# Gated convolution and spatial-mixing transformer block, prompt and sample tokens

A Trainium2 kernel in raw Bass for eight cores, and a series of changes to it. Each change is traced through the code, then its result is given.

Each of eight cores runs one transformer block over 2048 prompt rows in two passes of 1024, and the second pass adds 16 sample rows. A small scheduler, `Prog`, appends every instruction to one of five engine queues; tokens kept per named resource (`last_write`, `readers`) give the semaphore waits. Weights stream through an eight-slot ring by DMAs on the pool queue, and a slot is loaded again only after `release` of its item. `TileNorm` norms are scaled into `xnb` buffers and transposed into `xn`, by the PE and a PSUM bank or by a DMA. The eight PSUM banks are handed out by number or by rotation, and the resource `("ps", b)` orders their users.

## The inputs

The reference program's inputs, by name, type and shape, before any split over the cores:

~~~text
x_prompt: float32 [8, 2048, 1024]
x_sample: float32 [128, 1, 1024]
p_prompt: float32 [1, 8, 2048, 256]
p_sample: float32 [1, 128, 1, 256]
state_conv_a: float32 [1, 128, 2, 1024]
state_conv_ffn: float32 [1, 128, 2, 5632]
g_mix: float32 [1, 1024]
w_in: float32 [1, 1024, 7168]
w_conv_a: float32 [1, 3, 1024]
w_out_a: float32 [1, 1024, 1024]
g_v: float32 [1, 1024]
w_spatial: float32 [1, 8, 128, 128]
b_spatial: float32 [1, 8, 128]
w_out_b: float32 [1, 1024, 1024]
w_o: float32 [1, 1024, 1024]
g_ffn: float32 [1, 1024]
w_up: float32 [1, 1024, 5632]
w_conv_ffn: float32 [1, 3, 5632]
w_down: float32 [1, 2816, 1024]
g_ple: float32 [1, 1024]
w_ple_gate: float32 [1, 1024, 1024]
w_ple: float32 [1, 256, 1024]
g_final: float32 [1024]
~~~

## The kernel

This version passes the check below. Parts that the changes do not touch are left out, as marked.

~~~python
import contextlib
import itertools
import numpy as np
import concourse.bass as bass
import concourse.mybir as mybir
from concourse.bass_utils import run_bass_kernel_spmd
F32 = mybir.dt.float32
BF16 = mybir.dt.bfloat16
AF = mybir.ActivationFunctionType
ALU = mybir.AluOpType
D = 1024
SEQ = 2048
NS = 16
DFF = 2816
NIN = 7168
PD = 256
EPS = 1e-6
NCORES = 8
TT = 1040
WB = 1044
NCST = 128 + 56 + 132 + 8
def slab_items():
# ... lines 23 to 44 left out
ITEMS = slab_items()
ITEM_W = {"w256": 256, "w512": 512, "ple": 1024}
ITEM_OFF = list(itertools.accumulate([128 * nk * ITEM_W[kind] for kind, _, _, nk, _ in ITEMS], initial=0))
NWPK = ITEM_OFF[-1]
class Prog:
    ENGS = ("pe", "act", "dve", "pool", "sp")
    def __init__(self):
        self.ops = {e: [] for e in self.ENGS}
        self.ticket = {e: 0 for e in self.ENGS}
        self.pending = {e: False for e in self.ENGS}
        self.last_write = {}
        self.readers = {}
        self.known = {e: {} for e in self.ENGS}
        self.dma_count = {}
# ... lines 59 to 83 left out
    def _register(self, tok, reads, writes):
        for r in reads:
            d = self.readers.setdefault(r, {})
            if d.get(tok[0], 0) < tok[1]:
                d[tok[0]] = tok[1]
        for w in writes:
            self.last_write[w] = tok
            self.readers[w] = {}
    @staticmethod
    def _flat(seq):
        out = []
        for x in seq:
            if isinstance(x, list):
                out.extend(x)
            else:
                out.append(x)
        return out
    def op(self, eng, fn, reads=(), writes=(), signal=True):
        reads = self._flat(reads); writes = self._flat(writes)
        waits = self._deps(eng, reads, writes)
        if signal:
            self.ticket[eng] += 1
            tok = (eng, self.ticket[eng])
            self.pending[eng] = False
        else:
            tok = (eng, self.ticket[eng] + 1)
            self.pending[eng] = True
        self.ops[eng].append((fn, waits, ("eng", eng) if signal else None))
        self._register(tok, reads, writes)
        return tok
    def dma(self, eng, fn, sem, reads=(), writes=(), tok_override=None):
        reads = self._flat(reads); writes = self._flat(writes)
        waits = self._deps(eng, reads, writes)
        self.dma_count[sem] = self.dma_count.get(sem, 0) + 1
        tok = tok_override or (sem, 16 * self.dma_count[sem])
        self.ops[eng].append((fn, waits, ("dma", sem)))
        self._register(tok, reads, writes)
        return tok
    def final_wait(self, eng, toks):
        deps = {}
        for k, v in toks:
            deps[k] = max(deps.get(k, 0), v)
        self.ops[eng].append((None, list(deps.items()), None))
    def sem_names(self):
        names = set(self.ENGS)
        names.update(self.dma_count.keys())
        return sorted(names)
# ... lines 131 to 151 left out
class Rot:
    def __init__(self, items):
        self.items = items
        self.i = 0
        self.held = set()
    def get(self, hold=False):
        while True:
            q = self.i % len(self.items)
            self.i += 1
            if q not in self.held:
                break
        if hold:
            self.held.add(q)
        return self.items[q]
    def free(self, res):
        self.held = {q for q in self.held if self.items[q][1] != res}
def bc_mid(ap, reps):
    p = [list(x) for x in ap.ap]
    return bass.AP(ap.tensor, ap.offset, [p[0], [0, reps], p[1]])
def bc_last(ap, reps):
    p = [list(x) for x in ap.ap]
    return bass.AP(ap.tensor, ap.offset, [p[0], p[1], [0, reps]])
def build_program():
    nc = bass.Bass("TRN2", target_bir_lowering=False)
    P = Prog()
    def din(name, shape):
        return nc.dram_tensor(name, list(shape), F32, kind="ExternalInput").ap()
    def dout(name, shape):
        return nc.dram_tensor(name, list(shape), F32, kind="ExternalOutput").ap()
# ... lines 181 to 192 left out
    with es:
        def sb(name, shape, dt):
            return es.enter_context(nc.sbuf_tensor("s_" + name, list(shape), dt))
# ... lines 196 to 233 left out
        PS = es.enter_context(nc.psum_tensor("pq", [128, 4096], F32))
        wideR = Rot([(wides[i], [("wd", i, 0), ("wd", i, 1)]) for i in range(8)])
        xnbR = Rot([(xnbs[i], ("xnb", i)) for i in range(6)])
        class PsRot:
            def __init__(self):
                self.i = 0
                self.held = set()
            def get(self, n=1, hold=False):
                for d in range(16):
                    s = (self.i + d) % 8
                    if s + n <= 8 and not any(b in self.held for b in range(s, s + n)):
                        break
                else:
                    raise RuntimeError("no psum banks")
                self.i = (s + n) % 8
                if hold:
                    self.held.update(range(s, s + n))
                return PS[:, s * 512:(s + n) * 512], [("ps", b) for b in range(s, s + n)]
            def free(self, res):
                for r in res:
                    self.held.discard(r[1])
            def at(self, s, n=1):
                return PS[:, s * 512:(s + n) * 512], [("ps", b) for b in range(s, s + n)]
        psR = PsRot()
        tp_ctr = [0]
        def tp_bank():
            tp_ctr[0] += 1
            return psR.at(6 + tp_ctr[0] % 2)
        stat_ctr = [0]
        def stat():
            i = stat_ctr[0]
            stat_ctr[0] += 1
            assert i < 96
            return i
        def gcols(gi):
            return cols1[:, gi * 8:gi * 8 + 8]
        def wca(tap, j):
            return cols1[:, 32 + tap * 8 + j: 32 + tap * 8 + j + 1]
        def wcf(tap, c):
            return wcfT[:, tap * 44 + c: tap * 44 + c + 1]
        def MM(out, lhsT, rhs, start, stop, reads, writes, signal):
            P.op("pe", lambda e: e.matmul(out, lhsT=lhsT, rhs=rhs, start=start, stop=stop),
                 reads=reads, writes=writes, signal=signal)
        def TP(out, in_, ident, reads, writes, signal):
            P.op("pe", lambda e: e.transpose(out=out, in_=in_, identity=ident), reads=reads, writes=writes, signal=signal)
        def ACTV(out, in_, func, reads, writes, **kw):
            P.op("act", lambda e: e.activation(out=out, in_=in_, func=func, **kw), reads=reads, writes=writes)
        def ACP(out, in_, reads, writes):
            P.op("act", lambda e: e.copy(out=out, in_=in_), reads=reads, writes=writes)
        def TTT(eng, out, in0, in1, op, reads, writes):
            P.op(eng, lambda e: e.tensor_tensor(out=out, in0=in0, in1=in1, op=op), reads=reads, writes=writes)
        def STT(out, in0, scalar, in1, op0, op1, reads, writes):
            P.op("dve", lambda e: e.scalar_tensor_tensor(out=out, in0=in0, scalar=scalar, in1=in1, op0=op0, op1=op1),
                 reads=reads, writes=writes)
        def CPY(eng, out, in_, reads, writes):
            P.op(eng, lambda e: e.tensor_copy(out=out, in_=in_), reads=reads, writes=writes)
        outs_tok = []
        def store(dst, src, sem, src_res):
            outs_tok.append(P.dma("sp", (lambda e: e.dma_start(out=dst, in_=src)), sem, reads=[src_res]))
        def sem_of(res):
            return "st%d" % res[0][1]
        all_items = ITEMS + ITEMS
        NIT = len(all_items)
        class Ring:
            def __init__(self):
                self.next_load = 0
                self.limit = 1
                self.slot_ptr = 0
                self.occupant = [None] * 8
                self.released = set()
                self.item_slot = {}
            def _try_load(self):
                i = self.next_load
                if i >= NIT or i >= self.limit:
                    return False
                kind, w, k0, nk, c0 = all_items[i]
                ns = 2 if kind == "w512" else 1
                s = self.slot_ptr
                if ns == 2 and s % 2 == 1:
                    s = (s + 1) % 8
                for q in range(ns):
                    occ = self.occupant[(s + q) % 8]
                    if occ is not None and occ not in self.released:
                        return False
                width = ITEM_W[kind]
                flat = ring[:, s:s + ns, :].rearrange("p a b -> p (a b)")
                land = flat[:, 0:nk * width]
                dst = land.rearrange("p (k n) -> p k n", k=nk)
                o = ITEM_OFF[i % len(ITEMS)]
                wsrc = wpk_d[o:o + 128 * nk * width].rearrange("(p l) -> p l", p=128)
                res = [("ring", (s + q) % 8) for q in range(ns)]
                P.dma("pool", (lambda e: e.dma_start(out=land, in_=wsrc)), f"wr{s}", writes=res)
                for q in range(ns):
                    self.occupant[(s + q) % 8] = i
                self.item_slot[i] = (dst, res)
                self.slot_ptr = (s + ns) % 8
                self.next_load += 1
                return True
            def prefetch(self):
                while self._try_load():
                    pass
            def release(self, i):
                self.released.add(i)
                self.prefetch()
        R = Ring()
        item_ctr = [0]
        def next_item():
            i = item_ctr[0]
            item_ctr[0] += 1
            R.prefetch()
            assert i in R.item_slot, (i, R.next_load)
            dst, res = R.item_slot[i]
            return i, dst, res
        def load(dst, src, sem, writes, eng="sp", reads=()):
            P.dma(eng, (lambda e: e.dma_start(out=dst, in_=src)), sem, reads=reads, writes=writes)
        def load_h(pss, t, after=()):
            r0 = pss * 1024 + t * 128
            P.dma("sp", (lambda e: e.dma_start(out=h[:, t, :], in_=x_d[r0:r0 + 128, :])), f"xh{t}", reads=after, writes=[("h", t)])
        def load_xst(t):
            r0 = 1024 + t * 128
            P.dma("sp", (lambda e: e.dma_start(out=xst[t], in_=x_d[r0:r0 + 128, :])), f"xq{t}",
                  reads=["R1busy"], writes=[("xst", t)])
        load(cst[:, :], cst_d[:, :], "ldcst", ["cst"], eng="act")
        load_h(0, 0)
        load_h(0, 1)
        P.op("pool", lambda e: e.memset(mhalf[:], -0.5), writes=["mhalf"])
        P.op("pool", lambda e: e.memset(epsc[:, 0:1], EPS), writes=["epsc"])
        P.op("pool", lambda e: e.memset(epsc[:, 1:2], 4.0 * EPS), writes=["epsc"])
        R.prefetch()
        v0r = R.item_slot[0][1]
        for t, after in ((2, [("h", 0)]), (3, v0r), (4, [("h", 1)] + v0r), (5, [("h", 2)]), (6, [("h", 3)]), (7, [("h", 4)])):
            load_h(0, t, after)
        P.op("pool", lambda e: e.memset(ones[:], 1.0 / 1024.0), writes=["ones"])
        P.op("pool", lambda e: e.memset(carry_a[:], 0.0), writes=[("carry_a", j) for j in range(8)])
        ACTV(st_r[:, 95:96], mhalf[:, 0:1], AF.Gelu_apprx_tanh, ["mhalf"], [("rr", 95)])
        CPY("dve", idb[:], idf, ["cst"], ["idb"])
        def load_gain(g):
            load(gbc[:], g.partition_broadcast(128), "ldg", ["gbc"])
        def setup_loads():
            rd = [("vn", 7)]
            load(gbc[:], g_v.partition_broadcast(128), "ldg", ["gbc"], reads=rd)
            stg = [wideR.get(hold=True) for _ in range(2)]
            load(stg[0][0][:, 0:1024], w_spatial[:, :], "ldws", [stg[0][1]])
            load(stg[1][0][:, 0:128], tri_d[:, :], "ldtri", [stg[1][1]])
            load(bbcw[:, :], b_spatial.rearrange("j t -> (j t)").partition_broadcast(128), "ldbb", ["bbc"])
            load(saT[:].rearrange("p s r j -> p (s r j)"), sa_d[:, :], "ldsa", ["saT"])
            load(sfT[:].rearrange("p s r c -> p (s r c)"), sf_d[:, :], "ldsf", ["sfT"])
            load(hs[:].rearrange("p k s -> p (k s)"), xs_d[:, :], "ldxs", ["hs"])
            load(gfbc[:], g_final.partition_broadcast(128), "ldgf", ["gfbc"])
            return stg
        def setup_spatial(stg):
            (ws, wsr), (tr, trr) = stg
            TTT("dve", WsT[:], ws[:, 0:1024].rearrange("p (j t) -> p j t", j=8), bc_mid(tr[:, 0:128], 8), ALU.mult, [wsr, trr], ["WsT"])
            for j in range(8):
                P.op("dve", lambda e, j=j: e.tensor_scalar_mul(out=Ds[:, j, :], in0=idf[0:16, 0:16], scalar1=w00[0:16, j:j + 1]),
                     reads=["cst"], writes=["Ds"])
            wideR.free(wsr)
            wideR.free(trr)
        def sumsq(src, reads, junk, junk_res, rows, scale=1.0 / 32.0):
            si = stat()
            ACTV(junk, src, AF.Square, reads, [junk_res, ("ss", si)], scale=scale, accum_out=st_ss[0:rows, si:si + 1])
            return si
        def rstd_col(si, rows, e4=0):
            ss = st_ss[0:rows, si:si + 1]
            TTT("pool", ss, ss, epsc[0:rows, e4:e4 + 1], ALU.add, [("ss", si), "epsc"], [("ss", si)])
            TTT("pool", st_r[0:rows, si:si + 1], ss, mhalf[0:rows, 0:1], ALU.pow, [("ss", si), "mhalf"], [("rr", si)])
        class TileNorm:
            def __init__(self, src, src_res, rows, col0, tile, gi, dma=True, junk=None, eng="dve"):
                self.src, self.src_res, self.rows, self.col0, self.tile, self.gi = src, src_res, rows, col0, tile, gi
                self.dma, self.junk, self.eng = dma, junk, eng
                self.xb = None
            def take(self):
                if self.xb is None:
                    self.xb, self.xbr = xnbR.get(hold=True)
            def sq(self):
                if self.junk is None:
                    self.take()
                    junk, jres = self.xb, self.xbr
                else:
                    junk, jres = self.junk
                self.si = sumsq(self.src, [self.src_res], junk[0:self.rows, 0:D], jres, self.rows)
                rstd_col(self.si, self.rows, 1 if self.gi else 0)
            def scale(self):
                self.take()
                out, r = self.xb[0:self.rows, :], st_r[0:self.rows, self.si:self.si + 1]
                rd = [self.src_res, ("rr", self.si)]
                if self.dma:
                    STT(out, self.src, r, gbc[0:self.rows, :], ALU.mult, ALU.mult, rd + ["gbc"], [self.xbr])
                    dst = xn[:, :, self.col0:self.col0 + self.rows]
                    P.dma("sp", lambda e: e.dma_start_transpose(out=dst, in_=out), f"tr{self.tile}", reads=[self.xbr], writes=[("xn", self.tile)])
                    xnbR.free(self.xbr)
                elif self.eng == "act":
                    ACTV(out, self.src, AF.Identity, rd, [self.xbr], scale=r)
                else:
                    P.op("dve", lambda e: e.tensor_scalar_mul(out=out, in0=self.src, scalar1=r), reads=rd, writes=[self.xbr])
            def tp(self, bank=None):
                pz, pzr = bank if bank is not None else tp_bank()
                pzb = pz.bitcast(BF16)
                r = self.rows
                for k in range(8):
                    TP(pzb[:, k * r:(k + 1) * r], self.xb[0:r, k * 128:(k + 1) * 128], idb[0:r, 0:r], [self.xbr, "idb"], pzr, k == 7)
                TTT("dve", xn[:, :, self.col0:self.col0 + r], pzb[:, 0:8 * r].rearrange("p (k t) -> p k t", k=8),
                    bc_last(gcols(self.gi), r), ALU.mult, pzr + ["cst"], [("xn", self.tile)])
                xnbR.free(self.xbr)
        class Pipe:
            def __init__(self):
                self.q = []
                self.unscaled = []
            def push(self, tn):
                tn.sq()
                self.scale()
                self.unscaled.append(tn)
                if not tn.dma:
                    self.q.append(tn)
            def scale(self):
                while self.unscaled:
                    self.unscaled.pop(0).scale()
            def pop_tp(self, bank=None):
                self.q.pop(0).tp(bank)
        def xtiles(c0, n):
            return [("xn", t) for t in range(c0 // 128, (c0 + n - 1) // 128 + 1)]
        def proj(pt, ptr, wv, wres, u, src, src_res, c0, n):
            for k in range(8):
                MM(pt[:, 0:n], wv[:, k, u * 128:(u + 1) * 128], src[:, k, c0:c0 + n], k == 0, k == 7, wres + src_res, ptr, k == 7)
        def sample_sq():
            sq, sqr = xnbR.get()
            sq3 = sq[:, 0:8 * NS].rearrange("p (k s) -> p k s", k=8)
            ACTV(sq3, hs[:, :, :], AF.Square, ["hs"], [sqr])
            return sq3, sqr
# ... lines 463 to 471 left out
            def finish():
                TTT("dve", t3, hs[:, :, :], bc_mid(rsS[:, 1, :], 8), ALU.mult, ["hs", "rsS1"], [wdr])
                dst, dst_res = (t3, [wdr]) if out is None else out
                TTT("dve", dst, t3, bc_last(gcols(gi), NS), ALU.mult, [wdr, "cst"], dst_res)
                wideR.free(wdr)
                return wd, wdr
            return finish
        pipeA = Pipe()
        def A_push(pss, t):
            if pss == 0:
                pipeA.push(TileNorm(h[:, t, :], ("h", t), 128, t * 128, t, 0, dma=False))
            else:
                pipeA.push(TileNorm(xst[t], ("xst", t), 128, t * 128, t, 0, dma=False, eng="act"))
        vit = {}
        v_si = {}
        b_ctr = [0]
        def B_mm(pss, half, t):
            if half not in vit:
                vit[half] = next_item()
            _, wv, wres = vit[half]
            rows = NS if t == 8 else 128
            pz, pzr = psR.at(b_ctr[0] % 6)
            b_ctr[0] += 1
            for k in range(8):
                MM(pz[0:rows, :], xn[:, k, t * 128:t * 128 + rows], wv[:, k, :], k == 0, k == 7, wres + [("xn", t)], pzr, k == 7)
            ACTV(vn3[0:rows, t, half * 512:(half + 1) * 512], pz[0:rows, :], AF.Gelu_apprx_tanh, pzr, [("vn", t)])
            if half == 1:
                jk, jkr = xnbR.get()
                v_si[t] = sumsq(vn3[0:rows, t, :], [("vn", t)], jk[0:rows, :], jkr, rows)
                rstd_col(v_si[t], rows)
        def V_norm(pss, t):
            rows = NS if t == 8 else 128
            si = v_si[t]
            if pss == 1 and t >= 7:
                ob, obr = wideR.get()
                STT(ob[0:rows, 0:D], vn3[0:rows, t, :], st_r[0:rows, si:si + 1], gbc[0:rows, :], ALU.mult, ALU.mult,
                    [("vn", t), ("rr", si), "gbc"], [obr])
                store(cv_d[:, :] if t == 7 else cvs_d[:, :], ob[0:rows, 0:D], sem_of(obr), obr)
            STT(vn3[0:rows, t, :], vn3[0:rows, t, :], st_r[0:rows, si:si + 1], gbc[0:rows, :], ALU.mult, ALU.mult,
                [("vn", t), ("rr", si), "gbc"], [("vn", t)])
        heads = []
        for t in range(8):
            jk, jkr = wideR.get()
            heads.append(TileNorm(h[:, t, :], ("h", t), 128, t * 128, t, 0, dma=False, junk=(jk[:, 0:512].bitcast(BF16), jkr)))
            heads[t].sq()
            if t == 5:
                R.limit = 2
                R.prefetch()
        R.limit = NIT
        R.prefetch()
        heads[0].scale()
        heads[1].scale()
        heads[0].tp()
        heads[1].tp()
        heads[2].scale()
        for t in range(8):
            B_mm(0, 0, t)
            if t + 3 < 8:
                heads[t + 3].scale()
            if t + 2 < 8:
                heads[t + 2].tp()
        stg = setup_loads()
        for t in range(8):
            B_mm(0, 1, t)
        for half in range(2):
            R.release(vit.pop(half)[0])
        for pss in range(2):
            samp = pss == 1
            if samp:
                blocks = [(0, 347), (347, 347), (694, 346)]
            else:
                blocks = [(0, 512), (512, 512)]
            NB = len(blocks)
            ntile = 9 if samp else 8
            vjobs = [8] * (ntile - 8) + list(range(8))
            for jp in range(4):
# ... lines 548 to 550 left out
                for u in range(2):
                    j = jp * 2 + u
                    tx, txr = wideR.get(); cx, cxr = wideR.get()
                    if pss == 0:
                        P.op("pool", lambda e, cx=cx: e.memset(cx[:, 0:2], 0.0), writes=[cxr])
                    else:
                        CPY("pool", cx[:, 0:2], carry_a[:, :, j], [("carry_a", j)], [cxr])
                    for bi, (c0, n) in enumerate(blocks):
                        pX, pXr = psR.get()
                        proj(pX, pXr, wx, wxr, u, xn, xtiles(c0, n), c0, n)
                        ACP(tx[:, c0:c0 + n], pX[:, 0:n], pXr, [txr])
                    for bi, (c0, n) in enumerate(blocks):
                        pC, pCr = psR.get()
                        proj(pC, pCr, wc, wcr, u, xn, xtiles(c0, n), c0, n)
                        TTT("dve", cx[:, 2 + c0:2 + c0 + n], pC[:, 0:n], tx[:, c0:c0 + n], ALU.mult, pCr + [txr], [cxr])
# ... lines 566 to 608 left out
                def wv(o, n):
                    return bc_last(o, n)
# ... lines 611 to 696 left out
            def up_mm(pp, ppr, wv_, wvr, u, q):
                proj(pp[:, q * 512:(q + 1) * 512], [ppr[q]], wv_, wvr, u, xn, xtiles(q * 512, 512), q * 512, 512)
            def up_conv(pp, ppr, cc):
                acc, accr = wideR.get()
                a = acc[:, 0:1024]
                ACTV(a, pp, AF.Identity, ppr + ["cst"], [accr], scale=wcf(2, cc))
                ACP(carry_f[:, :, cc], pp[:, 1022:1024], ppr + (["corr"] if pss == 1 else []), [("carry_f", cc)])
                STT(a[:, 1:1024], pp[:, 0:1023], wcf(1, cc), a[:, 1:1024], ALU.mult, ALU.add,
                    ppr + [accr, "cst", ("carry_f", cc)], [accr])
                STT(a[:, 2:1024], pp[:, 0:1022], wcf(0, cc), a[:, 2:1024], ALU.mult, ALU.add, ppr + [accr, "cst"], [accr])
                if pss == 1:
                    TTT("dve", a[:, 0:2], a[:, 0:2], corr[:, cc, :], ALU.add, [accr, "corr"], [accr])
                return a, accr
            def up_gate(c, fa, fb):
                def run():
                    ACTV(fa[0], fa[0], AF.Gelu_apprx_tanh, [fa[1]], [fa[1]])
                    TTT("pool", act[:, c, 0:1024], fa[0], fb[0], ALU.mult, [fa[1], fb[1]], [("act", c)])
                return run
            def up_sample(c, wa, war, wb, wbr, u):
                pz, pzr = psR.at(6)
                proj(pz, pzr, wa, war, u, xn, [("xn", 8)], 1024, NS)
                proj(pz[:, NS:2 * NS], pzr, wb, wbr, u, xn, [("xn", 8)], 1024, NS)
                o = sfT[:, 0, 1, c:c + 1]
                dst = bass.AP(o.tensor, o.offset, [[NS * 2 * 44, 128], [22, 2], [88, NS]])
                ACP(dst, pz[:, 0:2 * NS].rearrange("p (a s) -> p a s", a=2), pzr + ["sfT"], [("sfTo", c), ("sfTo", c + 22)])
            npair = 3 if samp else 4
            pair_ctr = [0]
            def new_pair():
                q = pair_ctr[0] % npair
                pair_ctr[0] += 1
                return psR.at(2 * q, 2)
            for cp in range(11):
# ... lines 729 to 742 left out
                for o in order:
                    if o == "T6":
                        pipe.pop_tp(psR.at(6 if samp else 7))
                    elif o == "T7":
                        pipe.pop_tp(psR.at(7 if samp else 5))
                    elif o in ("S0", "S1"):
                        u = int(o[1])
# ... lines 750 to 758 left out
                    else:
                        u, ab_, q = o
                        if (u, ab_) not in pairs:
                            pairs[(u, ab_)] = new_pair()
                        pp, ppr = pairs[(u, ab_)]
                        up_mm(pp, ppr, wa if ab_ == "a" else wb, war if ab_ == "a" else wbr, u, q)
                R.release(ia); R.release(ib_)
            deferred.pop()()
            if samp:
                accs = []
                for half in range(2):
                    t1, t1r = wideR.get()
                    t3 = t1[:, 0:22 * NS].rearrange("p (c s) -> p c s", c=22)
                    up_v = sfT[:, :, 1, half * 22:(half + 1) * 22].rearrange("p s c -> p c s")
                    TTT("dve", t3, up_v, bc_last(wcfT[:, 88 + half * 22:88 + half * 22 + 22], NS), ALU.mult,
                        [("sfTo", c) for c in range(half * 22, half * 22 + 22)] + ["cst"], [t1r])
                    TTT("dve", t3, t3, saccf[:, half * 22:(half + 1) * 22, :], ALU.add, [t1r, "saccf"], [t1r])
                    accs.append((t3, t1r))
                (a3, a3r), (b3, b3r) = accs
                ACTV(a3, a3, AF.Gelu_apprx_tanh, [a3r], [a3r])
                TTT("dve", act[:, :, 1024:1040], a3, b3, ALU.mult, [a3r, b3r], [("act", "s")])
            if pss == 0:
                R.limit = len(ITEMS)
            pipe = Pipe()
            if samp:
                store(cf_d[:, :], carry_f[:].rearrange("p r c -> p (r c)"), "stcf", [("carry_f", c) for c in range(44)])
                store(cfs_d[:, :], sfT[:].rearrange("p s r c -> p (s r c)"), "stcfs", ["sfT"] + [("sfTo", c) for c in range(44)])
            for half in range(2):
                its = [next_item() for _ in range(3)]
                hc = slice(half * 512, (half + 1) * 512)
                for grp in range(2):
                    bk = [psR.at(grp * 4 + q) for q in range(4)]
                    if samp and grp == 1:
                        pHs, pHsr = psR.at(2)
                    for q in range(3):
                        _, wv_, wvr = its[q]
                        lo, hi = q * 8, min(22, q * 8 + 8)
                        for tt in range(4):
                            t = grp * 4 + tt
                            pp, ppr = bk[tt]
                            for c in range(lo, hi):
                                MM(pp, act[:, c, t * 128:(t + 1) * 128], wv_[:, c - lo, :], c == 0, c == 21,
                                   wvr + [("act", c)], ppr + (["R1busy"] if c == 21 else []), c == hi - 1)
                            if q == 2:
                                STT(h[:, t, hc], pp, 2.0, h[:, t, hc], ALU.mult, ALU.add, ppr + [("h", t)], [("h", t)])
                                if half == 1:
                                    pipe.push(TileNorm(h[:, t, :], ("h", t), 128, t * 128, t, 2))
                        if samp and grp == 1:
                            for i in range(4):
                                for c in range(lo, hi):
                                    MM(pHs[:, i * NS:(i + 1) * NS], wv_[:, c - lo, i * 128:(i + 1) * 128], act[:, c, 1024:1040],
                                       i == 0 and c == 0, i == 3 and c == 21, wvr + [("act", "s")],
                                       pHsr + (["R1busy"] if c == 21 else []), c == hi - 1)
                            if q == 2:
                                hh = hsf[:, half * 64:(half + 1) * 64]
                                STT(hh, pHs[:, 0:64], 2.0, hh, ALU.mult, ALU.add, pHsr + ["hs"], ["hs"])
                        if pss == 0 and half == 0:
                            if (grp, q) == (0, 2):
                                sqp = sample_sq()
                            if (grp, q) == (1, 0):
                                s_fin = sample_norm(0, (xn[:, :, 1024:1040], [("xn", 8)]), sqp, psR.at(0))
                            if (grp, q) == (1, 1):
                                s_fin()
                        if grp == 1:
                            if half == 1 and q == 0:
                                pipe.scale()
                            R.release(its[q][0])
            pipe.scale()
            if pss == 0:
                for t in range(8):
                    load_xst(t)
            if samp:
                sqp = sample_sq()
            wg = [next_item() for _ in range(2)]
            ipl, wpl, wplr = next_item()
            def y_sq(rec):
                t, tg, tgr = rec
                jk, jkr = xnbR.get()
                si = sumsq(tg[:, 0:D], [tgr], jk[:, :], jkr, 128)
                rstd_col(si, 128, 1)
                return (t, tg, tgr, si)
            def y_out(rec):
                t, tg, tgr, si = rec
                STT(tg[:, 0:D], tg[:, 0:D], st_r[:, si:si + 1], gfbc[:, :], ALU.mult, ALU.mult, [tgr, ("rr", si), "gfbc"], [tgr])
                store(y_d[pss * 1024 + t * 128:pss * 1024 + (t + 1) * 128, :], tg[:, 0:D], sem_of(tgr), tgr)
            def sample_I(i0, i1):
                for i in range(i0, i1):
                    for k in range(8):
                        MM(pIs[:, i * NS:(i + 1) * NS], wg[i // 4][1][:, k, (i % 4) * 128:(i % 4 + 1) * 128], xn[:, k, 1024:1040], k == 0, k == 7,
                           wg[i // 4][2] + [("xn", 8)], pIsr, k == 7)
                    for k in range(2):
                        MM(pIs[:, 128 + i * NS:128 + (i + 1) * NS], wpl[:, k, i * 128:(i + 1) * 128], pT[:, k, 1024:1040], k == 0, k == 1,
                           wplr + [("pT", 2)], pIsr, k == 1)
            def sample_tail():
                tg, tgr = wideR.get()
                ACTV(tg[:, 0:128], pIs[:, 0:128], AF.Tanh, pIsr, [tgr], scale=0.5)
                STT(tg[:, 0:128], tg[:, 0:128], 1.0, pIs[:, 128:256], ALU.add, ALU.mult, [tgr] + pIsr, [tgr])
                TTT("dve", hsf, tg[:, 0:128], hsf, ALU.add, [tgr, "hs"], ["hs"])
                return sample_sq()
            def y_last(tg, tgr, pG, pGr, pE, pEr, t):
# ... lines 859 to 876 left out
                for half in range(2):
                    hc, r = hcs[half], tgr[half]
                    STT(tg[:, hc], tg[:, hc], st_r[:, si[1]:si[1] + 1], gfbc[:, hc], ALU.mult, ALU.mult, [r, ("rr", si[1]), "gfbc"], [r])
                    store(y_d[pss * 1024 + t * 128:pss * 1024 + (t + 1) * 128, hc], tg[:, hc], "sty%d" % half, [r])
            pr = [0]
            def pair():
                pr[0] += 1
                return psR.at(2 * ((pr[0] - 1) % 3), 2)
            plus = []
            normed = []
            for t in range(8):
                tr = slice(t * 128, (t + 1) * 128)
                pG, pGr = pair()
                pE, pEr = pair()
                last = samp and t == 7
                if last:
                    tg, tgr = wideR.get()
                for op, half in ((0, 0), (1, 0), (0, 1), (1, 1)) if last else ((0, 0), (0, 1), (1, 0), (1, 1)):
                    if op == 0:
                        _, wv_, wvr = wg[half]
                        for k in range(8):
                            MM(pG[:, half * 512:(half + 1) * 512], xn[:, k, tr], wv_[:, k, :], k == 0, k == 7, wvr + [("xn", t)], [pGr[half]], k == 7)
                    else:
                        for k in range(2):
                            MM(pE[:, half * 512:(half + 1) * 512], pT[:, k, tr], wpl[:, k, half * 512:(half + 1) * 512], k == 0, k == 1,
                               wplr + [("pT", 0)], [pEr[half]], k == 1)
                if last:
                    yl = y_last(tg, tgr, pG, pGr, pE, pEr, t)
                    next(yl)
                    normed.append(y_sq(plus.pop()))
                    next(yl)
                    next(yl)
                    while normed:
                        y_out(normed.pop(0))
                    for _ in yl:
                        pass
                    break
                tg, tgr = wideR.get()
                ACTV(tg[:, 0:D], pG, AF.Tanh, pGr, [tgr], scale=0.5)
                if plus:
                    normed.append(y_sq(plus.pop()))
                STT(tg[:, 0:D], tg[:, 0:D], 1.0, pE, ALU.add, ALU.mult, [tgr] + pEr, [tgr])
                TTT("dve" if samp and t >= 4 else "pool", tg[:, 0:D], tg[:, 0:D], h[:, t, :], ALU.add, [tgr, ("h", t)], [tgr])
                plus.append((t, tg, tgr))
                while len(normed) > (0 if samp and t >= 5 else 1):
                    y_out(normed.pop(0))
                if pss == 0 and t == 2:
                    R.limit = len(ITEMS) + 2
                    R.prefetch()
                if pss == 0 and t > 0:
                    A_push(1, t - 1)
                    if len(pipeA.q) > 2:
                        pipeA.pop_tp(psR.at(7) if t < 5 else None)
                if samp:
                    if t == 0:
                        s_fin = sample_norm(2, (xn[:, :, 1024:1040], [("xn", 8)]), sqp, psR.at(7))
                    if t == 1:
                        s_fin()
                    if t in (2, 3):
                        pIs, pIsr = psR.at(7)
                        sample_I((t - 2) * 4, (t - 2) * 4 + 4)
                    if t == 3:
                        sqp = sample_tail()
                    if t == 4:
                        s_fin = sample_norm(3, None, sqp, psR.at(7))
                    if t == 5:
                        wd, wdr = s_fin()
# ... lines 944 to 947 left out
            if pss == 0:
                A_push(1, 7)
                normed.append(y_sq(plus.pop()))
                B_mm(1, 0, 8)
                pipeA.scale()
                B_mm(1, 0, 0)
                for t in range(1, 8):
                    if pipeA.q and t in (1, 2, 4):
                        pipeA.pop_tp()
                    if normed:
                        y_out(normed.pop(0))
                    B_mm(1, 0, t)
                    if t == 4:
                        R.limit = NIT
                        R.prefetch()
                load_gain(g_v)
                for t in [8] + list(range(8)):
                    B_mm(1, 1, t)
                    if t < 8:
                        load_h(1, t)
                for half in range(2):
                    R.release(vit.pop(half)[0])
        P.final_wait("sp", outs_tok)
        sems = {n: es.enter_context(nc.semaphore(n)) for n in P.sem_names()}
        with nc.Block() as block:
            P.emit(block, sems)
    return nc
_CACHE = {}
def by_channel(a):
    n = a.shape[-1] // 128
    return a.reshape(-1, n, 128).transpose(2, 0, 1).reshape(128, -1)
def by_row(a, rows):
    return a.reshape(128, rows, -1).transpose(1, 2, 0).reshape(rows, -1)
def make_in_maps(x_prompt, x_sample, p_prompt, p_sample, state_conv_a, state_conv_ffn,
                 g_mix, w_in, w_conv_a, w_out_a, g_v, w_spatial, b_spatial, w_out_b, w_o,
                 g_ffn, w_up, w_conv_ffn, w_down, g_ple, w_ple_gate, w_ple, g_final):
    f = lambda a: np.ascontiguousarray(np.asarray(a, dtype=np.float32))
    by = lambda a: by_channel(np.asarray(a, dtype=np.float32))
    cst = np.concatenate([np.eye(128, dtype=np.float32), by(g_mix[0]), by(g_ffn[0]), by(g_ple[0]), by(g_final), by(w_conv_a[0]),
                          by(w_conv_ffn[0]), np.broadcast_to(np.asarray(w_spatial[0], dtype=np.float32)[:, 0, 0], (128, 8))], axis=1)
    ws = {"w_in": w_in, "w_out_a": w_out_a, "w_out_b": w_out_b, "w_o": w_o, "w_up": w_up, "w_down": w_down,
          "w_ple_gate": w_ple_gate, "w_ple": w_ple}
    ws = {n: np.asarray(a[0], dtype=np.float32) for n, a in ws.items()}
    wpk = np.concatenate([ws[n][k0 * 128:(k0 + nk) * 128, c0:c0 + ITEM_W[kind]].reshape(nk, 128, -1).transpose(1, 0, 2).ravel()
                          for kind, n, k0, nk, c0 in ITEMS])
    shared = {
        "g_v": f(g_v[0]), "g_ffn": f(g_ffn[0]), "g_ple": f(g_ple[0]), "g_final": f(g_final), "cst": f(cst), "tri": np.triu(np.ones((128, 128), dtype=np.float32)),
        "wpk": wpk, "w_spatial": f(np.asarray(w_spatial[0]).transpose(2, 0, 1).reshape(128, 1024)), "b_spatial": f(b_spatial[0]),
    }
    in_maps = []
    for c in range(NCORES):
        sl = slice(c * NS, (c + 1) * NS)
        d = dict(shared)
        d["x"] = f(x_prompt[c])
        d["xs"] = f(np.asarray(x_sample[sl, 0]).reshape(NS, 8, 128).transpose(2, 1, 0).reshape(128, 8 * NS))
        d["p"] = f(np.asarray(p_prompt[0, c]).reshape(SEQ, 2, 128).transpose(2, 1, 0))
        d["ps"] = f(np.asarray(p_sample[0, sl, 0]).reshape(NS, 2, 128).transpose(2, 1, 0))
        d["sa"] = f(by(state_conv_a[0, sl])); d["sf"] = f(by(state_conv_ffn[0, sl]))
        in_maps.append(d)
    return in_maps
def kernel(x_prompt, x_sample, p_prompt, p_sample, state_conv_a, state_conv_ffn,
           g_mix, w_in, w_conv_a, w_out_a, g_v, w_spatial, b_spatial, w_out_b, w_o,
           g_ffn, w_up, w_conv_ffn, w_down, g_ple, w_ple_gate, w_ple, g_final):
    if "nc" not in _CACHE:
        _CACHE["nc"] = build_program()
    nc = _CACHE["nc"]
    in_maps = make_in_maps(x_prompt, x_sample, p_prompt, p_sample, state_conv_a, state_conv_ffn,
                           g_mix, w_in, w_conv_a, w_out_a, g_v, w_spatial, b_spatial, w_out_b, w_o,
                           g_ffn, w_up, w_conv_ffn, w_down, g_ple, w_ple_gate, w_ple, g_final)
    res = run_bass_kernel_spmd(nc, in_maps, core_ids=list(range(NCORES)))
    rs_ = res.results
    y_prompt = np.stack([rs_[c]["y"] for c in range(NCORES)])
    y_sample = np.concatenate([rs_[c]["ys"].reshape(128, 8, NS).transpose(2, 1, 0).reshape(NS, D) for c in range(NCORES)])[:, None, :]
    ca_p = np.stack([by_row(rs_[c]["ca"], 2) for c in range(NCORES)])[None]
    ca_s = np.concatenate([by_row(rs_[c]["cas"], NS * 2).reshape(NS, 2, D) for c in range(NCORES)])[None]
    cv_p = np.stack([rs_[c]["cv"] for c in range(NCORES)])[None]
    cv_s = np.concatenate([rs_[c]["cvs"] for c in range(NCORES)])[None, :, None, :]
    cf_p = np.stack([by_row(rs_[c]["cf"], 2) for c in range(NCORES)])[None]
    cf_s = np.concatenate([by_row(rs_[c]["cfs"], NS * 2).reshape(NS, 2, 2 * DFF) for c in range(NCORES)])[None]
    return (y_prompt.astype(np.float32), y_sample.astype(np.float32), ca_p.astype(np.float32), ca_s.astype(np.float32),
            cv_p.astype(np.float32), cv_s.astype(np.float32), cf_p.astype(np.float32), cf_s.astype(np.float32))
~~~

## The check

Each version is built for the chip and then run in the instruction-level simulator with its race detector on. The run must end, and the outputs must be finite and agree with the reference within bounds. A version can fail by a data race (a PSUM bank conflict among them), a semaphore race, a deadlock, NaN or inf, wrong values, a read of memory that it has not written, or a refusal by the build. The simulator fills memory that was never written with NaN and refuses most reads of bytes that still belong to an earlier tile.

## Change 1, to the kernel above

~~~diff
--- before.py
+++ after.py
@@ -322,10 +322,15 @@
                 o = ITEM_OFF[i % len(ITEMS)]
                 wsrc = wpk_d[o:o + 128 * nk * width].rearrange("(p l) -> p l", p=128)
                 res = [("ring", (s + q) % 8) for q in range(ns)]
-                P.dma("pool", (lambda e: e.dma_start(out=land, in_=wsrc)), f"wr{s}", writes=res)
+                if i == 0:
+                    for q, wr in ((0, ["v0a"]), (1, res)):
+                        P.dma("pool", (lambda e, q=q: e.dma_start(out=land[:, q * 2048:(q + 1) * 2048], in_=wsrc[:, q * 2048:(q + 1) * 2048])),
+                              "wv0a" if q == 0 else f"wr{s}", writes=wr)
+                else:
+                    P.dma("pool", (lambda e: e.dma_start(out=land, in_=wsrc)), f"wr{s}", writes=res)
                 for q in range(ns):
                     self.occupant[(s + q) % 8] = i
-                self.item_slot[i] = (dst, res)
+                self.item_slot[i] = (dst, res + ["v0a"] if i == 0 else res)
                 self.slot_ptr = (s + ns) % 8
                 self.next_load += 1
                 return True
@@ -360,8 +365,7 @@
         P.op("pool", lambda e: e.memset(epsc[:, 0:1], EPS), writes=["epsc"])
         P.op("pool", lambda e: e.memset(epsc[:, 1:2], 4.0 * EPS), writes=["epsc"])
         R.prefetch()
-        v0r = R.item_slot[0][1]
-        for t, after in ((2, [("h", 0)]), (3, v0r), (4, [("h", 1)] + v0r), (5, [("h", 2)]), (6, [("h", 3)]), (7, [("h", 4)])):
+        for t, after in ((2, ["v0a"]), (3, [("h", 1), "v0a"]), (4, [("h", 2)]), (5, [("h", 3)]), (6, [("h", 4)]), (7, [("h", 5)])):
             load_h(0, t, after)
         P.op("pool", lambda e: e.memset(ones[:], 1.0 / 1024.0), writes=["ones"])
         P.op("pool", lambda e: e.memset(carry_a[:], 0.0), writes=[("carry_a", j) for j in range(8)])
@@ -383,9 +387,9 @@
             return stg
         def setup_spatial(stg):
             (ws, wsr), (tr, trr) = stg
-            TTT("dve", WsT[:], ws[:, 0:1024].rearrange("p (j t) -> p j t", j=8), bc_mid(tr[:, 0:128], 8), ALU.mult, [wsr, trr], ["WsT"])
+            TTT("pool", WsT[:], ws[:, 0:1024].rearrange("p (j t) -> p j t", j=8), bc_mid(tr[:, 0:128], 8), ALU.mult, [wsr, trr], ["WsT"])
             for j in range(8):
-                P.op("dve", lambda e, j=j: e.tensor_scalar_mul(out=Ds[:, j, :], in0=idf[0:16, 0:16], scalar1=w00[0:16, j:j + 1]),
+                P.op("pool", lambda e, j=j: e.tensor_scalar_mul(out=Ds[:, j, :], in0=idf[0:16, 0:16], scalar1=w00[0:16, j:j + 1]),
                      reads=["cst"], writes=["Ds"])
             wideR.free(wsr)
             wideR.free(trr)
@@ -521,8 +525,14 @@
         R.prefetch()
         heads[0].scale()
         heads[1].scale()
+        def warm(n):
+            pw, pwr = psR.at(5)
+            for q in range(n):
+                MM(pw[:, 0:128], ones[:], idb[:], True, True, ["ones", "idb"], pwr, q == n - 1)
         heads[0].tp()
+        warm(18)
         heads[1].tp()
+        warm(18)
         heads[2].scale()
         for t in range(8):
             B_mm(0, 0, t)
~~~

The first weight item is loaded by two DMAs with separate semaphores, early `load_h` waits are reordered, `setup_spatial` moves to the pool engine, and `warm` issues extra matmuls into bank 5. Two things are to be checked: whether every matmul on item 0 waits for both `wv0a` and the `wr` semaphore, and whether bank 5 holds no live result while `warm` writes it.

For `i == 0` the first DMA copies columns 0 to 2047 of `land`, signals `wv0a` and writes `"v0a"`. The second copies columns 2048 to 4095, signals `wr0` and writes both ring slots. With 512 columns per k, k 0 to 3 lie in the first half and k 4 to 7 in the second. `item_slot[0]` is `res + ["v0a"]`, and `B_mm` lists `wres + [("xn", t)]` as reads of every matmul. Each semaphore has one DMA here, so the matmuls wait for `wv0a` 16 and `wr0` 16. `i` is 0 only once, and `wr0` moves to 32 only for a load that waits for the readers of slot 0.

`heads[0].tp()` and `heads[1].tp()` use banks 7 and 6. `B_mm` takes `b_ctr[0] % 6`, so bank 5 first belongs to t = 5. Nothing reads the product of `warm`. The Trainium skill (TensorE: Matmul & The Clock Gate) has matmuls complete in program order, and k == 0 starts afresh, so t = 5 replaces those numbers. The reordered `load_h` calls wait only for loads issued earlier. `setup_spatial` keeps its `reads` and `writes` lists on the pool engine, so its waits move with it.

Verdict: it passes the check.

Result: the version passed the check.

## Change 2, to the kernel above

~~~diff
--- before.py
+++ after.py
@@ -777,8 +777,6 @@
                 (a3, a3r), (b3, b3r) = accs
                 ACTV(a3, a3, AF.Gelu_apprx_tanh, [a3r], [a3r])
                 TTT("dve", act[:, :, 1024:1040], a3, b3, ALU.mult, [a3r, b3r], [("act", "s")])
-            if pss == 0:
-                R.limit = len(ITEMS)
             pipe = Pipe()
             if samp:
                 store(cf_d[:, :], carry_f[:].rearrange("p r c -> p (r c)"), "stcf", [("carry_f", c) for c in range(44)])
@@ -802,7 +800,7 @@
                             if q == 2:
                                 STT(h[:, t, hc], pp, 2.0, h[:, t, hc], ALU.mult, ALU.add, ppr + [("h", t)], [("h", t)])
                                 if half == 1:
-                                    pipe.push(TileNorm(h[:, t, :], ("h", t), 128, t * 128, t, 2))
+                                    pipe.push(TileNorm(h[:, t, :], ("h", t), 128, t * 128, t, 2, dma=samp))
                         if samp and grp == 1:
                             for i in range(4):
                                 for c in range(lo, hi):
@@ -822,6 +820,9 @@
                         if grp == 1:
                             if half == 1 and q == 0:
                                 pipe.scale()
+                            if half == 1 and q < 2 and not samp:
+                                pipe.pop_tp(psR.at(0))
+                                pipe.pop_tp(psR.at(1))
                             R.release(its[q][0])
             pipe.scale()
             if pss == 0:
@@ -829,6 +830,8 @@
                     load_xst(t)
             if samp:
                 sqp = sample_sq()
+            if pss == 0:
+                R.limit = len(ITEMS) + 2
             wg = [next_item() for _ in range(2)]
             ipl, wpl, wplr = next_item()
             def y_sq(rec):
@@ -911,18 +914,19 @@
                     for _ in yl:
                         pass
                     break
+                if t < 4 and not samp:
+                    pipe.pop_tp(psR.at(6))
                 tg, tgr = wideR.get()
                 ACTV(tg[:, 0:D], pG, AF.Tanh, pGr, [tgr], scale=0.5)
                 if plus:
                     normed.append(y_sq(plus.pop()))
                 STT(tg[:, 0:D], tg[:, 0:D], 1.0, pE, ALU.add, ALU.mult, [tgr] + pEr, [tgr])
                 TTT("dve" if samp and t >= 4 else "pool", tg[:, 0:D], tg[:, 0:D], h[:, t, :], ALU.add, [tgr, ("h", t)], [tgr])
+                if pss == 0:
+                    load_h(1, t)
                 plus.append((t, tg, tgr))
-                while len(normed) > (0 if samp and t >= 5 else 1):
+                if len(normed) > 1:
                     y_out(normed.pop(0))
-                if pss == 0 and t == 2:
-                    R.limit = len(ITEMS) + 2
-                    R.prefetch()
                 if pss == 0 and t > 0:
                     A_push(1, t - 1)
                     if len(pipeA.q) > 2:
@@ -960,11 +964,8 @@
                     if t == 4:
                         R.limit = NIT
                         R.prefetch()
-                load_gain(g_v)
                 for t in [8] + list(range(8)):
                     B_mm(1, 1, t)
-                    if t < 8:
-                        load_h(1, t)
                 for half in range(2):
                     R.release(vit.pop(half)[0])
         P.final_wait("sp", outs_tok)
@@ -991,7 +992,7 @@
     wpk = np.concatenate([ws[n][k0 * 128:(k0 + nk) * 128, c0:c0 + ITEM_W[kind]].reshape(nk, 128, -1).transpose(1, 0, 2).ravel()
                           for kind, n, k0, nk, c0 in ITEMS])
     shared = {
-        "g_v": f(g_v[0]), "g_ffn": f(g_ffn[0]), "g_ple": f(g_ple[0]), "g_final": f(g_final), "cst": f(cst), "tri": np.triu(np.ones((128, 128), dtype=np.float32)),
+        "g_v": f(g_v[0]), "g_final": f(g_final), "cst": f(cst), "tri": np.triu(np.ones((128, 128), dtype=np.float32)),
         "wpk": wpk, "w_spatial": f(np.asarray(w_spatial[0]).transpose(2, 0, 1).reshape(128, 1024)), "b_spatial": f(b_spatial[0]),
     }
     in_maps = []
~~~

The first pass's last norm goes through PE transposes, `load_h(1, t)` moves into the gate loop, the ring limits change, and the reload of `g_v` and two host inputs are removed. Two things are to be checked: whether `gbc` holds the gain that `V_norm` and `TileNorm.scale` each expect in the second pass, and whether `make_in_maps` supplies every input the program declares and reads.

`gbc` is one buffer for several gains. `V_norm` multiplies by it as the `g_v` gain, and the `self.dma` branch of `TileNorm.scale` multiplies by it as the gain that `gi` names. `setup_loads` puts `g_v` there in the first pass; the deleted `load_gain(g_v)` put it back before `B_mm(1, 1, t)`. With `dma=samp` the second pass still sends `gi` 2 through `gbc`. If the first pass puts another gain in `gbc` after `g_v`, the second pass's `V_norm` is left with that one, which is one fault.

A gain in `gbc` is a row of 1024 values broadcast over 128 partitions; `cst` holds gains only as columns for `gcols`. The kernel above takes `g_ffn` both as columns of `cst` and as a row in `shared`; the columns serve `tp`, so the row is there for `gbc` and the `dma` tiles of the feed-forward norm, whose load is among the lines left out. The diff changes no declaration or load of that input, yet `shared` drops it together with `g_ple`. Its memory is never written and holds NaN, and the broadcast reads all of it. The first pass's feed-forward norm comes before any second-pass `V_norm`, so NaN is met first.

Verdict: it produces NaN or inf.

Result: the version produced NaN or inf.

~~~text
NonfiniteError: g_ffn has 131072 nan elements, 100%
~~~

## Change 3, on top of change 1

~~~diff
--- before.py
+++ after.py
@@ -330,7 +330,7 @@
                     P.dma("pool", (lambda e: e.dma_start(out=land, in_=wsrc)), f"wr{s}", writes=res)
                 for q in range(ns):
                     self.occupant[(s + q) % 8] = i
-                self.item_slot[i] = (dst, res + ["v0a"] if i == 0 else res)
+                self.item_slot[i] = (dst, res)
                 self.slot_ptr = (s + ns) % 8
                 self.next_load += 1
                 return True
~~~

The resource list stored for ring item 0 no longer includes `"v0a"`, leaving only the ring slot resources. Two things are to be checked: whether the matmuls reading the first half of item 0 are ordered after the DMA that signals `wv0a`, and whether a later load into the same slots is ordered after that DMA and those reads.

`item_slot[0]` now holds `("ring", 0)` and `("ring", 1)`, whose last writer is the second DMA, so `B_mm` waits for `wr0` 16 and lists no `"v0a"`. Its k 0 to 3 read columns 0 to 2047, written by the first DMA. Both DMAs are issued from the pool queue, the first one first, each over 128 partitions. The Trainium skill (DMA: Bandwidth & Descriptors) says that one SWDGE queue is allocated, that all 16 engines post the +1, and that each +1 lands only after every earlier write of that engine. `wr0` gets no increment from the first DMA, so 16 there means that every engine has posted behind its share of the first half. The matmuls read landed bytes.

A later load into slot 0 or 1 lists that slot as a write, and the matmuls are registered as readers of both slots. `_try_load` also needs item 0 in `released`, which happens after the last `B_mm` of the half is queued. That load waits for those matmuls, and they ran after `wr0` 16, hence after both DMAs.

Verdict: it passes the check.

Result: the version passed the check.

## Change 4, to the kernel above

~~~diff
--- before.py
+++ after.py
@@ -777,8 +777,6 @@
                 (a3, a3r), (b3, b3r) = accs
                 ACTV(a3, a3, AF.Gelu_apprx_tanh, [a3r], [a3r])
                 TTT("dve", act[:, :, 1024:1040], a3, b3, ALU.mult, [a3r, b3r], [("act", "s")])
-            if pss == 0:
-                R.limit = len(ITEMS)
             pipe = Pipe()
             if samp:
                 store(cf_d[:, :], carry_f[:].rearrange("p r c -> p (r c)"), "stcf", [("carry_f", c) for c in range(44)])
@@ -802,7 +800,7 @@
                             if q == 2:
                                 STT(h[:, t, hc], pp, 2.0, h[:, t, hc], ALU.mult, ALU.add, ppr + [("h", t)], [("h", t)])
                                 if half == 1:
-                                    pipe.push(TileNorm(h[:, t, :], ("h", t), 128, t * 128, t, 2))
+                                    pipe.push(TileNorm(h[:, t, :], ("h", t), 128, t * 128, t, 2, dma=samp))
                         if samp and grp == 1:
                             for i in range(4):
                                 for c in range(lo, hi):
@@ -822,6 +820,9 @@
                         if grp == 1:
                             if half == 1 and q == 0:
                                 pipe.scale()
+                            if half == 1 and q < 2 and not samp:
+                                pipe.pop_tp(psR.at(0))
+                                pipe.pop_tp(psR.at(1))
                             R.release(its[q][0])
             pipe.scale()
             if pss == 0:
@@ -829,6 +830,8 @@
                     load_xst(t)
             if samp:
                 sqp = sample_sq()
+            if pss == 0:
+                R.limit = len(ITEMS) + 2
             wg = [next_item() for _ in range(2)]
             ipl, wpl, wplr = next_item()
             def y_sq(rec):
@@ -911,6 +914,8 @@
                     for _ in yl:
                         pass
                     break
+                if t < 4 and not samp:
+                    pipe.pop_tp(psR.at(6))
                 tg, tgr = wideR.get()
                 ACTV(tg[:, 0:D], pG, AF.Tanh, pGr, [tgr], scale=0.5)
                 if plus:
@@ -920,9 +925,6 @@
                 plus.append((t, tg, tgr))
                 while len(normed) > (0 if samp and t >= 5 else 1):
                     y_out(normed.pop(0))
-                if pss == 0 and t == 2:
-                    R.limit = len(ITEMS) + 2
-                    R.prefetch()
                 if pss == 0 and t > 0:
                     A_push(1, t - 1)
                     if len(pipeA.q) > 2:
~~~

The first pass's last norm uses PE transposes through banks 0, 1 and 6 in place of DMA transposes, and `R.limit` is set at a different point. Two things are to be checked: whether each `pop_tp` takes a scaled `TileNorm` and fills its `xn` tile before the gate matmuls read it, and whether those banks hold no unread result when transposed into.

`push` squares a norm and scales the one before it. In half 1, group 0 pushes tiles 0 to 3 and leaves only tile 3 unscaled. `pipe.scale()` at `q == 0` of group 1 scales it, and the pops take tiles 0 and 1, then 2 and 3 at q 1. Tiles 4 to 7 are pushed at q 2, the `pipe.scale()` after the loops scales tile 7, and gate trips 0 to 3 pop them. That makes 8 pushes and 8 pops, with at most four of the six `xnbR` buffers held. Gate trip t reads `("xn", t)`: tiles 0 to 3 are filled before the loop, tiles 4 to 7 four trips ahead.

Group 1 accumulates in banks 4 to 7. The sums in banks 0 and 1 were read by group 0's `STT`, and that in bank 6 by group 1's; each lists `ppr`, and `TP` lists the same bank as a write. In trips 0 to 3, `pair` uses banks 0 to 5 and `pipeA` bank 7.

A higher `R.limit` overwrites nothing, because `_try_load` refuses a slot whose occupant is not released.

Verdict: it passes the check.

Result: the version passed the check.
